# A change to a kernel

A Trainium2 kernel in raw Bass. Each change is traced through the code before it is run; then its result is given, and at the end why.

## The inputs

From the reference program:

~~~python
D_MODEL = 2048
BATCH = 1
SEQ = 256
DEPTH = 2
D_MIX = D_MODEL
GROUP_W = D_MIX // 4
EPS = 1e-6
ROPE_THETA = 10000.0
RET_HEADS = 4
RET_HD = GROUP_W // RET_HEADS
RET_CHUNK = 128
GLA_HEADS = 4
GLA_DK = GROUP_W // 2 // GLA_HEADS
GLA_DV = GROUP_W // GLA_HEADS
GLA_GATE_RANK = 16
GLA_TAU = 16.0
GLA_CHUNK = 64
POOL_GROUPS = 4
POOL_GW = GROUP_W // POOL_GROUPS
POOL_WINDOWS = (2, 4, 8, 16)
MLA_HEADS = 4
MLA_NOPE = 128
MLA_ROPE = 64
MLA_V = GROUP_W // MLA_HEADS
MLA_Q_RANK = D_MODEL // 4
MLA_KV_RANK = D_MODEL // 8
MLA_QBLOCK = 128
SPLIT_SIZES = (
    GROUP_W, GROUP_W, GROUP_W, GROUP_W,
    GLA_HEADS * GLA_DK, GLA_HEADS * GLA_DK, GROUP_W, GROUP_W,
    GLA_GATE_RANK, GLA_GATE_RANK,
    GROUP_W, GROUP_W,
    MLA_Q_RANK, MLA_KV_RANK, MLA_ROPE, GROUP_W,
)
IN_COLS = sum(SPLIT_SIZES)
kernel_name = "bidir_hybrid_headgroup_block"
_drawn_inputs = setup_inputs
def setup_inputs(seed: int = 0) -> dict:
    key = jax.random.key(seed)
    ks = jax.random.split(key, 20)
    f32 = jnp.float32
    def nrm(k, shape, scale):
        return jax.random.normal(k, shape, f32) * scale
    def gain(k, shape):
        return 1.0 + 0.02 * jax.random.normal(k, shape, f32)
    return {
        "x": jax.random.normal(ks[0], (BATCH, SEQ, D_MODEL), f32),
        "norm_g": gain(ks[1], (DEPTH, D_MODEL)),
        "w_in": nrm(ks[2], (DEPTH, D_MODEL, IN_COLS), D_MODEL ** -0.5),
        "ret_norm_g": gain(ks[3], (DEPTH, GROUP_W)),
        "gla_wa2_f": nrm(ks[4], (DEPTH, GLA_GATE_RANK, GLA_HEADS * GLA_DK), GLA_GATE_RANK ** -0.5),
        "gla_ba_f": nrm(ks[5], (DEPTH, GLA_HEADS * GLA_DK), 0.1),
        "gla_wa2_b": nrm(ks[6], (DEPTH, GLA_GATE_RANK, GLA_HEADS * GLA_DK), GLA_GATE_RANK ** -0.5),
        "gla_ba_b": nrm(ks[7], (DEPTH, GLA_HEADS * GLA_DK), 0.1),
        "gla_norm_g": gain(ks[8], (DEPTH, GROUP_W)),
        "pool_w": nrm(ks[9], (DEPTH, POOL_GROUPS, POOL_GW, POOL_GW), POOL_GW ** -0.5),
        "pool_scale": gain(ks[10], (DEPTH, GROUP_W)),
        "mla_q_norm_g": gain(ks[11], (DEPTH, MLA_Q_RANK)),
        "mla_wq_b": nrm(ks[12], (DEPTH, MLA_Q_RANK, MLA_HEADS * (MLA_NOPE + MLA_ROPE)), MLA_Q_RANK ** -0.5),
        "mla_kv_norm_g": gain(ks[13], (DEPTH, MLA_KV_RANK)),
        "mla_wkv_b": nrm(ks[14], (DEPTH, MLA_KV_RANK, MLA_HEADS * (MLA_NOPE + MLA_V)), MLA_KV_RANK ** -0.5),
        "mla_qk_norm_q": gain(ks[15], (DEPTH, MLA_NOPE + MLA_ROPE)),
        "mla_qk_norm_k": gain(ks[16], (DEPTH, MLA_NOPE + MLA_ROPE)),
        "w_out": nrm(ks[17], (DEPTH, D_MIX, D_MODEL), D_MIX ** -0.5),
    }
def setup_inputs(seed=0):
    import zlib
    import numpy as np
    out = dict(_drawn_inputs(seed))
    spreads = {}
    factors = {'ret_norm_g': 7.433,
     'gla_ba_f': 4.872,
     'gla_ba_b': 4.912,
     'gla_norm_g': 7.328,
     'pool_scale': 8.0,
     'mla_q_norm_g': 8.0,
     'mla_kv_norm_g': 8.0,
     'mla_qk_norm_q': 8.0,
     'mla_qk_norm_k': 8.0}
    for name, (base, spread) in spreads.items():
        noise = np.random.default_rng([zlib.crc32(name.encode()), seed]).standard_normal(out[name].shape)
        drawn = base * np.exp(spread * noise) if base else spread * noise
        out[name] = __import__('jax').numpy.asarray(drawn.astype(out[name].dtype))
    for name, factor in factors.items():
        out[name] = (out[name] * factor).astype(out[name].dtype)
    return out
~~~

## The kernel

This version passes the check below. Parts that the changes do not touch are left out, as marked.

~~~python
from contextlib import ExitStack
import concourse.bass as bass
from concourse import mybir
F32 = mybir.dt.float32
F32R = mybir.dt.float32r
I32 = mybir.dt.int32
U16 = mybir.dt.uint16
ALU = mybir.AluOpType
ACT = mybir.ActivationFunctionType
AX_X = mybir.AxisListType.X
P = 128
D_MODEL, SEQ, DEPTH = 2048, 256, 2
MT = SEQ // P
KT = D_MODEL // P
GROUP_W = D_MODEL // 4
HEADS = 4
# ... lines 17 to 31 left out
SLOT = {"D": 0, "B": GT, "A": 2 * GT, "C": 3 * GT}
STAGES = {}
for n_, w_ in (("mq", 512), ("lat", LAT_W), ("mg", 512), ("pv", 512), ("pg", 512), ("gqk", 512),
               ("gv", 512), ("gg", 512), ("rq", 512), ("rk", 512), ("rv", 512), ("rg", 512)):
    STAGES[n_] = (w_, "x", 0, KT, 2)
for i_ in range(2):
    STAGES[f"wq{i_}"] = (2 * QK_W, "y", SLOT["B"], Q_RANK // P, 2)
    STAGES[f"wkv{i_}"] = (512, "y", SLOT["A"], KV_RANK // P, 1)
for i_ in range(4):
    STAGES[f"out{i_}"] = (512, "y", 0, KT, 2)
ORDER = ([("mq", 8), ("lat", 8), ("mg", 8), ("pv", 2), ("wq0", 2), ("pv", 2), ("wq1", 2), ("pv", 2),
          ("wkv0", 2), ("pv", 1), ("wkv1", 2), ("pv", 1)]
         + [(n_, 8) for n_ in ("gqk", "gv", "gg", "rq", "rk", "rv", "rg", "pg")]
         + [("out0", 4), ("out1", 4), ("out0", 2), ("out1", 2), ("out0", 2), ("out1", 2), ("out2", 8), ("out3", 8)])
PAIR = {n_: i_ % 2 for i_, n_ in enumerate(
    ("mq", "lat", "mg", "pv", "gqk", "gv", "gg", "rq", "rk", "rv", "rg", "pg"))}
# ... lines 48 to 66 left out
for n_, w_ in (("ident", P), ("keep_f", P), ("keep_b", P),
               ("decay", HEADS * 3 * P), ("rcos", MT * HD // 2), ("rsin", MT * HD // 2),
               ("mcos", MT * ROPE // 2), ("msin", MT * ROPE // 2), ("mnsin", MT * ROPE // 2),
               ("edge", 2 * 4 * POOL_EDGE)):
    CONSTS[n_] = (nc_, w_)
    nc_ += w_
CONST_W = nc_
G_NORM, G_Y, G_QN, G_KVN, G_QK = 0, KT, 2 * KT, 2 * KT + 4, 2 * KT + 6
# ... lines 75 to 81 stand in the diff
class Signal:
    def __init__(self, sem, per_layer, primed, doubled=0, unit=1):
        self.sem, self.per_layer, self.primed, self.doubled, self.unit = sem, per_layer, primed, doubled, unit
    def at(self, l, n):
        extra = self.unit * self.doubled
        return self.sem, l * self.per_layer + (n + self.primed) + (extra if l else min(n, extra))
    def half(self, n):
        return self.sem, self.primed + (2 * n + 1) * self.unit
def build(nc, x_in, stream, mats_in, gains_in, consts_in, out):
    with ExitStack() as ctx:
# ... lines 92 to 115 left out
        la_all = sb("la_all", [P, 1024])
        sums_all = sb("sums_all", [P, 4 * (SEQ + 1)])
        stat = sb("stat", [P, 64])
        turned16 = sb("turned16", [P, 2 * GT, SEQ], U16)
# ... lines 120 to 123 left out
        def area(at, width, pattern=None, **sizes):
            v = work[:, at:at + width]
            return v.rearrange(pattern, **sizes) if pattern else v
        x_sq = area(4096, KT * SEQ, "p (k t) -> p k t", k=KT)
        blank = area(0, P)
        zq = area(0, 1024, "p (m c) -> p m c", m=MT)
# ... lines 130 to 143 left out
        before = area(0, 4 * (SEQ + 2 * POOL_EDGE), "p (g t) -> p g t", g=4)
        window = area(5184, 1024, "p (g t) -> p g t", g=4)
        zb = area(7424, 1024, "p (m a c) -> p m a c", m=MT, a=2)
# ... lines 147 to 161 left out
        v_a = area(6144, 1024, "p (m c) -> p m c", m=MT)
        def halves(words):
            return words.bitcast(U16).rearrange("p (m a c) -> p m a c", m=MT, a=2)
        gate0_row, gate1_row = (g[:].rearrange("p m c -> p (m c)") for g in (gate0, gate1))
        parts_q, parts_h, parts_r, parts_y = (halves(w) for w in (area(4096, 1024), gate1_row, la_all[:],
                                                                  area(2112, 1024)))
        whole_q, whole_r = area(5120, 1024), sums_all[:, 0:1024]
# ... lines 169 to 175 stand in the diff
        chunk_parts = (parts_y, mixed16, mixed16, parts_y)
        delta = whole_d
        cols, cols_d = iter(range(64)), iter(range(1728, 1792))
        def stats(n):
            at = [next(cols) for _ in range(n)][0]
            return stat[:, at:at + n]
        def stats_d(n):
            at = [next(cols_d) for _ in range(n)][0]
            return work[:, at:at + n]
        x_ms, x_rs = stats(MT), stats(MT)
# ... lines 186 to 236 left out
        yD_ready = signal("yD_ready", 8)
        parted, turned = signal("parted", PARTED["out3"]), signal("turned", 32 * len(TURNS))
        whole_ready = signal("whole_ready", len(TURNS))
        yTD_rounded, yTD_ready = signal("yTD_rounded", 4), signal("yTD_ready", 4)
        u_ready, pooled_ready = signal("u_ready", MT), signal("pooled_ready", 4)
        cm_filled, mixed_ready, yC_ready = signal("cm_filled", 2, primed=1), signal("mixed_ready", 2), signal("yC_ready", 1)
        yTC_rounded, yTC_ready = signal("yTC_rounded", 4), signal("yTC_ready", 4)
        zb_ready, v_b_ready = signal("zb_ready", MT), signal("v_b_ready", MT)
# ... lines 245 to 256 left out
        rq_turned, rk_turned = signal("rq_turned", 2), signal("rk_turned", 2)
# ... lines 258 to 284 left out
        def _(sp):
            def turn_by_dma(l, name, halves, m):
                steps = dict(TURNS)[name]
                sp.wait_ge(*parted.at(l, PARTED[name] - (steps - 1 - m if steps == 2 else 0)))
                if m == 0 and (l or name != "zq"):
                    sp.wait_ge(*whole_ready.at(l, TURN[name] - 1))
                if name in ("p0", "p1"):
                    sp.dma_start_transpose(turned_tile[:, m], halves[:, m]).then_inc(turned.sem, 16)
                else:
                    sp.dma_start_transpose(turned16[:, :, m * P:(m + 1) * P],
                                           halves[:, m].rearrange("p a c -> p (a c)")).then_inc(turned.sem, 16)
            for l in range(DEPTH):
                for j in range(GRANULES):
                    r = j % RING
                    if l == 0 and j < HALVED:
                        if j >= RING:
                            sp.wait_ge(*split[r].at(l, j // RING))
                        for i, sig in enumerate((x_loaded[j].sem, loaded[r].sem)):
                            sp.dma_start(xT[:, 2 * j + i, :], x_in[j // 2, :, 2 * (j % 2) + i]).then_inc(sig, 16)
# ... lines 304 to 312 stand in the diff
                        if j in (at, at + 1):
                            turn_by_dma(l, name, parts, j - at)
                    if l and j == 7:
                        for m in range(MT):
                            turn_by_dma(l - 1, "out3", chunk_parts[3], m)
                    sp.wait_ge(*split[r].at(l, j // RING))
                    sp.dma_start(raw[r][:], stream[l, j // RING, r]).then_inc(loaded[r].sem, 16)
# ... lines 320 to 328 left out
        def _(pe):
# ... lines 330 to 335 left out
            for l in range(DEPTH):
                pos = [0]
                def out_tile(j, t, slots, parts):
                    r = j % RING
                    into = bank[t]
                    for part in parts:
                        for i, slot in enumerate(slots):
                            at = slice(i * 512 + t * P, i * 512 + (t + 1) * P)
                            if part is lo:
# ... lines 345 to 353 left out
                    if lo in parts:
# ... lines 355 to 358 left out
                def last_chunk_granule(j, slots, first):
                    pe.wait_ge(*rounded[j % RING].at(l, j // RING + 1))
                    for t in range(4):
                        if first and t % 2 == 0:
                            pe.wait_ge(*parted.at(l, PARTED["out0"] + t))
# ... lines 364 to 367 left out
                def chunk_granule(j, c, slots):
# ... lines 369 to 372 left out
                    if slots[0] == 0:
                        pe.wait_ge(*(yA_ready.at(l, 8), mixed_ready.at(l, 2), taken[1].at(l, MT * PAIR_USES[1]),
                                     parted.at(l, PARTED["out0"]))[c])
# ... lines 376 to 391 left out
                def granules(upto):
                    for j in range(pos[0], upto):
# ... lines 394 to 408 left out
                        if first and name == "lat" and l:
                            pe.wait_ge(*parted.at(l - 1, PARTED["out2"]))
# ... lines 411 to 456 left out
                granules(12)
# ... lines 458 to 464 left out
                granules(20)
# ... lines 466 to 472 left out
                granules(25)
# ... lines 474 to 480 left out
                                              aT[rows].rearrange("p m t -> p (m t)"), start=True, stop=True)
                        if f:
                            mm.then_inc(la_filled.sem, 1)
                granules(47)
                pe.wait_ge(*q_turned.at(l, 1))
                turn(0, [qr[:, m, 2 * a:2 * a + 2, :].rearrange("p h c -> p (h c)") for a in range(2)
                         for m in range(MT)]).then_inc(tr_filled.sem, 1)
# ... lines 488 to 494 stand in the diff
                        if m == 0 and f == 0:
                            pe.wait_ge(*la_ready.at(l, 2))
                            pe.wait_ge(*qT_ready.at(l, 1))
                            pe.wait_ge(*kT_ready.at(l, 1))
                            pe.wait_ge(*qr_ready.at(l, 2))
                            pe.wait_ge(*kr_ready.at(l, 4))
                        for i, h in enumerate((2 * f, 2 * f + 1)):
                            acc = bank[b][:, i * SEQ:(i + 1) * SEQ]
                            q_hi = yT_hi[:, SLOT["B"] + h, m * P:(m + 1) * P]
                            q_lo = yT_lo[:, SLOT["B"] + h, m * P:(m + 1) * P]
                            k_hi, k_lo = yT_hi[:, SLOT["A"] + h, :], yT_lo[:, SLOT["A"] + h, :]
# ... lines 506 to 508 left out
                            nc.tensor.matmul(acc, yT_hi[:, SLOT["D"] + h, m * P:(m + 1) * P],
                                             yT_hi[:, SLOT["C"] + h, :], start=False, stop=False)
                            mm = nc.tensor.matmul(acc, yT_hi[:, SLOT["D"] + h, m * P:(m + 1) * P],
                                                  yT_lo[:, SLOT["C"] + h, :], start=False, stop=True)
                        mm.then_inc(sd_filled.sem, 1)
                scores_d(0)
                scores_d(1)
                def times_v(m):
                    for h in range(HEADS):
                        for j in range(MT):
                            mm = nc.tensor.matmul(bank[m][:, h * HD:(h + 1) * HD], probsT[m][:, h, j, :],
                                                  kv_sb[:, j, h, NOPE:NOPE + HD],
# ... lines 521 to 531 stand in the diff
                def scores_b(m):
                    for d in range(2):
                        for f in range(2):
                            for i in range(2):
                                rows = slice(64 * i, 64 * i + 64)
                                mm = nc.tensor.matmul(
                                    bank[(2 + 2 * m + i) % 4][:, (2 * d + f) * P:(2 * d + f + 1) * P],
                                    e_neg[rows, d, f, m * P:(m + 1) * P], q_heads[rows, d, f, m, :], start=True, stop=True)
# ... lines 540 to 543 left out
                pe.wait_ge(*yD_ready.at(l, 8))
                turn(0, [e_neg[:, d, f, d * P:(d + 1) * P] for d in range(2) for f in range(2)]
                     ).then_inc(kn_filled.sem, 1)
                granules(76)
# ... lines 548 to 558 left out
                granules(79)
# ... lines 560 to 571 left out
                granules(82)
# ... lines 573 to 581 left out
                granules(89)
# ... lines 583 to 588 left out
                granules(94)
                for h in range(HEADS):
# ... lines 591 to 596 left out
                    q_at, k_at = SLOT["A"] + h, SLOT["C"] + h
# ... lines 598 to 603 left out
                granules(98)
# ... lines 605 to 623 left out
                granules(GRANULES)
        @block.scalar
        def _(act):
# ... lines 627 to 629 left out
            for l in range(DEPTH):
                pos, step = [0], [0]
                gains = gains_all[:, l * GAIN_W:(l + 1) * GAIN_W]
                def splits(upto):
                    for j in range(pos[0], upto):
                        r = j % RING
                        act.wait_ge(*loaded[r].at(l, 16 * (j // RING + 1)))
                        act.wait_ge(*multiplied[r].at(l, j // RING))
                        per, width = len(PLAN[j][1]), STAGES[PLAN[j][0]][0]
                        cut = [t[r][:].rearrange("p (i n) -> p i n", i=2)[:, 0:per, 0:width] for t in (hi, raw)]
                        nc.scalar.activation(cut[0], cut[1], ACT.Copy).then_inc(rounded[r].sem, 1)
                    assert pos[0] <= upto
                    pos[0] = upto
# ... lines 643 to 648 left out
                def take(name, dst, rs, ready, func=ACT.Copy, cols=512):
                    stage_done(name)
                    a = PAIR[name]
                    for m in range(MT):
                        nc.scalar.activation(dst(m), pair[a][m][:, 0:cols], func,
                                             scale=rs[:, m:m + 1]).then_inc(ready.sem, 1)
                    act.wait_ge(*ready.at(l, take_n[name]))
                    for m in range(MT):
                        act.sem_inc(taken[a].sem, 1)
                take_n = {"mq": 2, "lat": 2, "mg": 2, "wq0": 2, "wq1": 4, "wkv0": 2, "wkv1": 4, "pv": 2,
                          "pg": 6, "gqk": 2, "gv": 2, "gg": 4, "rq": 2, "rk": 2, "rv": 2, "rg": 2}
                def round_tiles(f0, filled, rounded_, dst, b0, gain, n_banks=2, slot0=0):
                    for f in range(n_banks):
                        act.wait_ge(*filled.at(l, f0 + f + 1))
                        for i in range(2):
                            kt = 2 * f + i
                            nc.scalar.activation(dst[:, slot0 + kt, :], bank[(b0 + f) % 4][:, i * SEQ:(i + 1) * SEQ],
                                                 ACT.Copy, scale=gains[:, gain + kt:gain + kt + 1]
                                                 ).then_inc(rounded_.sem, 1)
                def round_whole(words, n, rounded_, slot, gain):
                    act.wait_ge(*whole_ready.at(l, TURN[n]))
                    for kt in range(GT):
                        nc.scalar.activation(yT_hi[:, slot + kt, :], words[:, kt * SEQ:(kt + 1) * SEQ], ACT.Copy,
                                             scale=gains[:, gain + kt:gain + kt + 1]
                                             ).then_inc(rounded_.sem, 1)
                def join(words, name):
                    act.wait_ge(*turned.at(l, 32 * TURN[name]))
                    nc.scalar.activation(words.bitcast(U16).rearrange("p (t a) -> p a t", a=2),
                                         turned16[:].rearrange("p (a k) t -> p a (k t)", a=2), ACT.Copy
                                         ).then_inc(whole_ready.sem, 1)
                def round_tile(kt):
                    nc.scalar.activation(xT_hi[:, kt, :], xT[:, kt, :], ACT.Copy,
# ... lines 681 to 685 left out
                def round_halves(j):
                    assert pos[0] == j
                    r = j % RING
                    for i in range(2):
# ... lines 690 to 697 left out
                        nc.scalar.activation(hi[r][:, half], raw[r][:, half], ACT.Copy).then_inc(rounded[r].sem, 1)
# ... lines 699 to 702 left out
                if l == 0:
                    act.wait_ge(cleared.sem, 1)
                    nc.scalar.activation(table_loader[:, 0:1], minus_half[:, 0:1], ACT.Copy)
# ... lines 706 to 720 left out
                take("mq", lambda m: zq[:, m, :], x_rs, zq_ready)
                splits(17)
                for m in range(MT):
                    nc.scalar.activation(gate0[:, m, :], zq[:, m, :], ACT.Square,
                                         accum_out=lq_sq[:, m:m + 1]).then_inc(lq_squared.sem, 1)
                splits(20)
                take("lat", lambda m: zlat[:, m, :], x_rs, zlat_ready, cols=LAT_W)
# ... lines 728 to 734 left out
                round_whole(whole_q, "zq", lqT_rounded, SLOT["B"], G_QN)
                splits(23)
                round_tiles(0, lk_filled, lkT_rounded, yT_hi, 2, G_KVN, n_banks=1, slot0=SLOT["A"])
                act.wait_ge(*aT_filled.at(l, 1))
                act.wait_ge(cleared.sem, 4)
                for d in range(2):
                    nc.scalar.activation(aT[64 * d + WA_ROW:64 * d + 64].rearrange("p m t -> p (m t)"),
                                         bank[3][WA_ROW:64, 0:SEQ], ACT.Copy).then_inc(aT_ready.sem, 1)
# ... lines 743 to 746 left out
                take("mg", lambda m: gate0[:, m, :], x_rs, gate0_ready, func=ACT.Silu)
# ... lines 748 to 756 left out
                take("wq0", lambda m: q_sb[:, m, 0:2, :].rearrange("p h c -> p (h c)"), lq_rs, q_ready, cols=2 * QK_W)
# ... lines 758 to 761 left out
                take("wq1", lambda m: q_sb[:, m, 2:4, :].rearrange("p h c -> p (h c)"), lq_rs, q_ready, cols=2 * QK_W)
# ... lines 763 to 768 left out
                act.wait_ge(*lk_rs_ready.at(l, 1))
                take("wkv0", lambda m: kv_sb[:, m, 0:2, :].rearrange("p h c -> p (h c)"), lk_rs, kv_ready)
                splits(41)
                take("wkv1", lambda m: kv_sb[:, m, 2:4, :].rearrange("p h c -> p (h c)"), lk_rs, kv_ready)
                for m in range(MT):
                    splits(41 + m)
                    act.wait_ge(*q_sq_read.at(l, 2))
# ... lines 776 to 783 stand in the diff
                                     whole_h.rearrange("p (h t) -> p h t", h=HEADS), ACT.Copy,
                                     scale=gains[:, G_QK:G_QK + 1]).then_inc(qT_rounded.sem, 1)
# ... lines 786 to 792 stand in the diff
                act.wait_ge(*tr_filled.at(l, 1))
                for i in range(2):
                    nc.scalar.activation(rotary(SLOT["D"], i, i), bank_rows(0, i), ACT.Copy).then_inc(qr_rounded.sem, 1)
                splits(50)
                act.wait_ge(*tr_filled.at(l, 2))
                for i in range(2):
                    for half in (i, 1 - i):
                        nc.scalar.activation(rotary(SLOT["C"], i, half), bank_rows(1, i), ACT.Copy
                                             ).then_inc(kr_rounded.sem, 1)
                splits(51)
                join(whole_k, "k")
                act.wait_ge(*whole_ready.at(l, TURN["k"]))
# ... lines 805 to 811 stand in the diff
                        act.wait_ge(*top_ready.at(l, n + 1))
                        for i in range(2):
                            h = 2 * f + i
                            at = m * HEADS + h
# ... lines 816 to 823 stand in the diff
                def decays(d):
                    act.wait_ge(*rel_ready.at(l, d + 1))
# ... lines 826 to 840 stand in the diff
                take("rq", lambda m: gate1[:, m, :], x_rs, z_rq_ready)
                splits(75)
                act.wait_ge(*kn_filled.at(l, 1))
                nc.scalar.activation(k_dec[:].rearrange("p d c -> p (d c)"), bank[0][:], ACT.Copy
                                     ).then_inc(k_dec_ready.sem, 1)
                splits(78)
                act.wait_ge(*e_mid_ready.at(l, 1))
                act.wait_ge(*kv_filled.at(l, 1))
                for d in range(2):
                    for a in range(2):
                        nc.scalar.activation(state[:, d, a, :], bank[1][:, (2 * d + a) * HD:(2 * d + a + 1) * HD],
                                             ACT.Copy, scale=e_mid[:, d, a, 0:1]).then_inc(state_ready.sem, 1)
                splits(80)
                act.wait_ge(*k_b_ready.at(l, 2))
                join(whole_d, "D")
                round_whole(whole_d, "D", yTD_rounded, SLOT["D"], G_Y + SLOT["D"])
# ... lines 857 to 867 left out
                take("rk", lambda m: z_rk[:, m, :], x_rs, z_rk_ready)
                splits(90)
                take("rv", lambda m: v_a[:, m, :], x_rs, v_a_ready)
                splits(91)
                act.wait_ge(*whole_ready.at(l, TURN["rq"]))
                nc.scalar.activation(yT_hi[:, SLOT["A"]:SLOT["A"] + HEADS, :],
                                     whole_r.rearrange("p (h t) -> p h t", h=HEADS), ACT.Copy
                                     ).then_inc(qa_rounded.sem, 1)
                splits(92)
                for f in range(2):
                    act.wait_ge(*ak_filled.at(l, f + 1))
                    nc.scalar.activation(yT_hi[:, SLOT["C"] + 2 * f:SLOT["C"] + 2 * f + 2, :],
                                         bank[2 + f][:].rearrange("p (h t) -> p h t", h=2), ACT.Copy
                                         ).then_inc(ka_rounded.sem, 1)
                splits(97)
                join(whole_b, "B")
                round_whole(whole_b, "B", yTB_rounded, SLOT["B"], G_Y + SLOT["B"])
# ... lines 885 to 891 left out
                take("rg", lambda m: gate1[:, m, :], x_rs, gate1_ready, func=ACT.Silu)
                splits(101)
                for m in range(MT):
                    act.wait_ge(*cm_filled.at(l, m + 1))
                    nc.scalar.activation(mixed[:, m * 512:(m + 1) * 512], bank[2 + m][:], ACT.Copy
                                         ).then_inc(mixed_ready.sem, 1)
                splits(106)
                act.wait_ge(*parted.at(l, PARTED["B"]))
                take("pg", lambda m: gate0[:, m, :], x_rs, gate0_ready, func=ACT.Silu)
                splits(109)
                round_whole(whole_a, "A", yTA_rounded, SLOT["A"], G_Y + SLOT["A"])
                splits(114)
                round_whole(whole_c, "C", yTC_rounded, SLOT["C"], G_Y + SLOT["C"])
# ... lines 905 to 907 left out
        def _(dve):
# ... lines 909 to 913 left out
            for l in range(DEPTH):
# ... lines 915 to 923 left out
                def splits(upto):
                    for j in range(pos[0], upto):
                        split_granule(l, j)
                    assert pos[0] <= upto
                    pos[0] = upto
# ... lines 929 to 941 left out
                def part(words, ready, n, parts):
                    dve.wait_ge(*ready.at(l, n))
                    nc.vector.tensor_copy(parts, words.bitcast(U16).rearrange("p (m c a) -> p m a c", m=MT, a=2)
                                          ).then_inc(parted.sem, 1)
                def join(words, n):
                    dve.wait_ge(*turned.at(l, 32 * TURN[n]))
                    nc.vector.tensor_copy(words.bitcast(U16).rearrange("p (t a) -> p a t", a=2),
                                          turned16[:].rearrange("p (a k) t -> p a (k t)", a=2)
                                          ).then_inc(whole_ready.sem, 1)
# ... lines 951 to 981 left out
                def part_chunk(l, c):
                    j = END[f"out{c}"] - 1
                    dve.wait_ge(*multiplied[j % RING].at(l, j // RING + 1))
                    for m in range(MT):
                        nc.vector.tensor_copy(chunk_parts[c][:, m], chunk_banks(c)[m][:].bitcast(U16).rearrange(
                            "p (c a) -> p a c", a=2)).then_inc(parted.sem, 1)
                def fold_chunk(l, c):
                    dve.wait_ge(*turned.at(l, 32 * TURN[f"out{c}"]))
                    nc.vector.tensor_copy(delta.bitcast(U16).rearrange("p (t a) -> p a t", a=2),
                                          turned16[:].rearrange("p (a k) t -> p a (k t)", a=2)).then_inc(whole_ready.sem, 1)
                    dve.wait_ge(*whole_ready.at(l, TURN[f"out{c}"]))
# ... lines 993 to 1023 left out
                part(area(0, 1024), zq_ready, MT, parts_q)
# ... lines 1025 to 1028 left out
                join(whole_q, "zq")
# ... lines 1030 to 1033 left out
                lo_whole(whole_q, lqT_rounded, lqT_ready, SLOT["B"], G_QN)
                splits(23)
                lo_tiles(lkT_rounded, lkT_ready, yT_hi, yT_lo, 2, G_KVN, n_banks=1, slot0=SLOT["A"])
# ... lines 1037 to 1049 left out
                for m in range(MT):
                    splits(35 + m)
                    dve.wait_ge(*q_ready.at(l, 4))
                    nc.vector.tensor_copy(parts_h[:, m].rearrange("p a (h c) -> p a h c", h=HEADS),
                                          q_sb[:, m, :, 0:NOPE].bitcast(U16).rearrange("p h (c a) -> p a h c", a=2)
                                          ).then_inc(parted.sem, 1)
                for m in range(MT):
                    splits(38 + m)
                    dve.wait_ge(*q_squared.at(l, m + 1))
                    nc.vector.tensor_reduce(q_sq[:, m * HEADS:(m + 1) * HEADS],
                                            sq_q[m].rearrange("p (h c) -> p h c", h=HEADS), AX_X, ALU.add
# ... lines 1061 to 1069 stand in the diff
                    return bcast(rope_tab[:, which, part].rearrange("p m (o c) -> p m o c", o=1), 2, n)
                chained(nc.vector.tensor_tensor(qr[:], q_sb[:, :, :, NOPE:], table(0, 0, HEADS), ALU.mult))
                for a in range(2):
                    chained(nc.vector.tensor_tensor(
                        rot_d[:, :, :, a * half:(a + 1) * half],
                        q_sb[:, :, :, NOPE + (1 - a) * half:NOPE + (2 - a) * half],
                        table(0, 1, HEADS)[:, :, :, a * half:(a + 1) * half], ALU.mult))
                nc.vector.tensor_tensor(qr[:], qr[:], rot_d[:], ALU.add).then_inc(q_turned.sem, 1)
# ... lines 1078 to 1090 left out
                at = slice(SLOT["B"], SLOT["B"] + HEADS)
# ... lines 1092 to 1100 left out
                                                    rope_tab[:, 1, 1, :, a * half:(a + 1) * half], ALU.mult))
                chained(nc.vector.tensor_tensor(kpe[:], kpe[:], kpe_x[:], ALU.add))
                splits(45)
                dve.wait_ge(*k_rs_ready.at(l, 1))
                nc.vector.tensor_tensor(kv_sb[:, :, :, 0:NOPE], kv_sb[:, :, :, 0:NOPE], bcast(per_head(k_rs), 3, NOPE),
                                        ALU.mult).then_inc(k_scaled.sem, 1)
                nc.vector.tensor_tensor(kr[:], bcast(kpe[:].rearrange("p m (o c) -> p m o c", o=1), 2, HEADS),
                                        bcast(per_head(k_rs), 3, ROPE), ALU.mult).then_inc(k_turned.sem, 1)
# ... lines 1109 to 1116 stand in the diff
                        nc.vector.tensor_tensor_scan(sums[:, d, f, 1:SEQ + 1], gate, gate, 0.0, ALU.add, ALU.bypass
                                                     ).then_inc(summed.sem, 1)
                splits(49)
                dve.wait_ge(*qr_rounded.at(l, 2))
                for i in range(2):
                    nc.vector.tensor_tensor(rotary(SLOT["D"], i, 1 - i), bank_rows(0, i),
                                            rotary(SLOT["D"], i, i).bitcast(F32), ALU.subtract
# ... lines 1124 to 1126 left out
                for i in range(2):
                    for half in (i, 1 - i):
                        nc.vector.tensor_tensor(rotary(SLOT["C"], i, half, yT_lo), bank_rows(1, i),
                                                rotary(SLOT["C"], i, i).bitcast(F32), ALU.subtract
                                                ).then_inc(kr_ready.sem, 1)
                splits(52)
                dve.wait_ge(*kT_rounded.at(l, 1))
                at = slice(SLOT["A"], SLOT["A"] + HEADS)
                nc.vector.scalar_tensor_tensor(
# ... lines 1136 to 1143 stand in the diff
                        dve.wait_ge(*sd_filled.at(l, n + 1))
                        at = slice(2 * n, 2 * n + 2)
                        chained(nc.vector.tensor_reduce(top[:, at], bank[(2 + n) % 4][:].rearrange("p (h j) -> p h j", h=2),
                                                        AX_X, ALU.max))
                        nc.vector.scalar_tensor_tensor(out=neg_top[:, at], in0=top[:, at], scalar=-1.0, in1=q_rs[:, at],
                                                       op0=ALU.mult, op1=ALU.mult).then_inc(top_ready.sem, 1)
                def part_probs(m):
# ... lines 1151 to 1162 stand in the diff
                    nc.vector.tensor_tensor(la[:, d, :].rearrange("p (f m t) -> p f m t", f=2, m=MT),
                                            sums[:, d, :, 1 - d:1 - d + SEQ].rearrange("p f (m t) -> p f m t", m=MT),
                                            bcast(middles[:, d].rearrange("p f (m o) -> p f m o", o=1), 3, P),
# ... lines 1166 to 1174 stand in the diff
                        at = slice(h * HD, (h + 1) * HD)
                        tile = bank[2 + h % 2][:, (2 * b + h // 2) * HD:(2 * b + h // 2 + 1) * HD] if spread else bank[b][:, at]
# ... lines 1177 to 1192 stand in the diff
                    for i in range(2):
                        chained(nc.vector.tensor_tensor_scan(
# ... lines 1195 to 1212 stand in the diff
                    ends = window[:, :, at:at + POOL_EDGE]
                    chained(nc.vector.tensor_tensor(ends, ends, edge[:, e], ALU.mult))
                for g, w in enumerate(POOL_WINDOWS):
                    nc.vector.scalar_tensor_tensor(out=pooledT[:, g, :], in0=window[:, g, :], scalar=1.0 / w,
                                                   in1=whole_u[:, g * SEQ:(g + 1) * SEQ], op0=ALU.mult,
                                                   op1=ALU.subtract).then_inc(pooled_ready.sem, 1)
# ... lines 1219 to 1234 stand in the diff
                        if m:
                            dve.wait_ge(*score_b_ready.at(l, i + 1))
                        nc.vector.tensor_tensor(
                            picked[i].bitcast(I32),
                            bank[(2 + 2 * m + i) % 4][:].rearrange("p (d f t) -> p d f t", d=2, f=2).bitcast(I32),
                            bcast(keep_bits[:].rearrange("p d (o t) -> p d o t", o=1), 2, 2), ALU.bitwise_and
                            ).then_inc(picked_ready.sem, 1)
# ... lines 1242 to 1262 left out
                def turn_sum(rot, turned):
                    ra = rot[:].rearrange("p (m h) (a c) -> p (m h) a c", m=MT, a=2)
                    tb = rot_a[:].rearrange("p (m h) (a c) -> p (m h) a c", m=MT, a=2)
                    for a, op in enumerate((ALU.subtract, ALU.add)):
                        nc.vector.tensor_tensor(ra[:, :, a, :], ra[:, :, a, :], tb[:, :, a, :], op
                                                ).then_inc(turned.sem, 1)
                splits(76)
                dve.wait_ge(*z_rq_ready.at(l, MT))
                turn_cos(gate1, rq_rot)
                splits(77)
                turn_sin(gate1)
                splits(78)
                pick(0)
# ... lines 1276 to 1281 stand in the diff
                splits(83)
                lo_whole(whole_d, yTD_rounded, yTD_ready, SLOT["D"], G_Y + SLOT["D"])
                splits(84)
                for m in range(MT):
                    head_squares(sq_b, m, ob_squared, o_sq_read)
                dve.wait_ge(*o_sq_read.at(l, 2))
                mean_square(o_sq, o_ms, HD, ob_ms_ready)
# ... lines 1289 to 1307 left out
                join(whole_r, "rq")
                splits(90)
                part(gate0_row, yB_ready, 8, parts_y)
                splits(91)
                dve.wait_ge(*qa_rounded.at(l, 1))
                at = slice(SLOT["A"], SLOT["A"] + HEADS)
# ... lines 1314 to 1316 left out
                lo_heads(ka_rounded, kT_a_ready, 2, SLOT["C"])
# ... lines 1318 to 1333 left out
                lo_whole(whole_b, yTB_rounded, yTB_ready, SLOT["B"], G_Y + SLOT["B"])
# ... lines 1335 to 1339 left out
                part(gate1_row, yA_ready, 8, parts_y)
# ... lines 1341 to 1343 left out
                nc.vector.tensor_tensor(gate0_row, mixed, gate0_row, ALU.mult).then_inc(yC_ready.sem, 1)
                splits(108)
                join(whole_a, "A")
                dve.wait_ge(*whole_ready.at(l, TURN["A"]))
                part(gate0_row, yC_ready, 1, parts_y)
                splits(110)
                lo_whole(whole_a, yTA_rounded, yTA_ready, SLOT["A"], G_Y + SLOT["A"])
                splits(113)
                join(whole_c, "C")
                splits(115)
                lo_whole(whole_c, yTC_rounded, yTC_ready, SLOT["C"], G_Y + SLOT["C"])
# ... lines 1355 to 1388 left out
        def _(pool):
# ... lines 1390 to 1396 left out
            for l in range(DEPTH):
# ... lines 1398 to 1402 left out
                rsqrt(x_ms, x_rs, x_ms_ready, x_rs_ready)
# ... lines 1404 to 1429 left out
        at, w = CONSTS[name]
# ... lines 1431 to 1460 left out
def lay_out(a):
    import numpy as np
    widths = (512, 512, 512, 512, 256, 256, 512, 512, 16, 16, 512, 512, 512, 256, 64, 512)
    names = ("rq", "rk", "rv", "rg", "gq", "gk", "gv", "gg", "af", "ab", "pv", "pg", "mq", "mkv", "mkr", "mg")
    at = dict(zip(names, np.cumsum((0,) + widths[:-1])))
    wide = dict(zip(names, widths))
    parts = {"lat": ("mkv", "af", "ab", "mkr"), "gqk": ("gq", "gk")}
    y_rows = [g * GROUP_W for g in (3, 1, 0, 2)]
    stream = np.zeros((DEPTH, GRANULES, P, 2, 512), np.float32)
    for l in range(DEPTH):
        for name, (width, src, base, n_slots, per) in STAGES.items():
# ... lines 1472 to 1478 left out
            else:
                w = np.concatenate([a["w_in"][l][:, at[n]:at[n] + wide[n]] for n in parts.get(name, (name,))], axis=1)
# ... lines 1481 to 1516 left out
~~~

## The check

Each version is built for the chip and then run in the instruction-level simulator with its race detector on. The run must end, and the outputs must be finite and agree with the reference within bounds. A version can fail by a data race, a semaphore race, a deadlock, NaN or inf, wrong values, a read of memory that it has not written, or a refusal by the build. The simulator fills memory that was never written with NaN and refuses most reads of bytes that still belong to an earlier tile. The race detector takes semaphore waits and drains, with what follows from them, as order. Queue order serves between TensorE's matmuls and transposes, except in the row-tile case below; on another engine it does not order a compute instruction's write after an earlier compute instruction's read, whatever the distance. It also counts as data races, when nothing orders them, two engines on one PSUM bank and 32-partition quadrant, reads included; two matmuls from different row tiles of one tiling mode into one bank and quadrant; and two Pool instructions in which different Q7 cores both read or both write the same 16 partitions, the cores being counted from each operand's start partition. A wait on an engine's compute instruction covers its earlier compute instructions. Most reads of SBUF or PSUM bytes last written under another tensor's name are refused, padding included.

## Change 1, to the kernel above

~~~diff
--- before.py
+++ after.py
@@ -75,7 +75,7 @@
 GAIN_W = 2 * KT + 8
 M_POOL, M_WA, M_ROPE = 0, GROUP_W, 2 * GROUP_W
 MAT_W = 2 * GROUP_W + 2 * ROPE
-TURNS = (("zq", 1), ("q", 2), ("u", 1), ("k", 2), ("p0", 1), ("p1", 1), ("zb", 1), ("D", 1), ("rq", 1), ("B", 1), ("A", 1), ("C", 1),
+TURNS = (("zq", 1), ("q", 2), ("k", 2), ("u", 1), ("p0", 1), ("p1", 1), ("zb", 1), ("D", 1), ("rq", 1), ("B", 1), ("A", 1), ("C", 1),
          ("out0", 2), ("out1", 2), ("out2", 2), ("out3", 2))
 TURN = {n_: i_ + 1 for i_, (n_, _) in enumerate(TURNS)}
 PARTED = {n_: sum(k_ for _, k_ in TURNS[:i_ + 1]) for i_, (n_, _) in enumerate(TURNS)}
@@ -169,7 +169,6 @@
         whole_u = q_heads[:].rearrange("p d f m t -> p (d f m t)")
         whole_h, whole_k, whole_z = whole_u, area(2304, 1024), sums_all[:, 0:1024]
         probs_parts = [w.bitcast(U16).rearrange("p (a c) -> p a c", a=2) for w in (gate1_row, area(6400, 1024))]
-        parts_k = halves(area(6400, 1024))
         whole_d, whole_b, whole_a, whole_c = sums_all[:, 0:1024], la_all[:], gate1_row, gate0_row
         mixed = area(4160, 1024)
         mixed16 = mixed.bitcast(U16).rearrange("p (m a c) -> p m a c", m=MT, a=2)
@@ -304,9 +303,9 @@
                             sp.dma_start(raw[r][:, i * 512:(i + 1) * 512],
                                          stream[l, j // RING, r, :, i * 512:(i + 1) * 512]).then_inc(sig, 16)
                         continue
-                    for name, at, parts in (("zq", 20, parts_q), ("q", 39, parts_h), ("u", 45, parts_h),
-                                            ("k", 48, parts_k), ("p0", 57, probs_parts[0]),
-                                            ("p1", 60, probs_parts[1]), ("zb", 66, parts_h), ("D", 70, parts_y), ("rq", 85, parts_r),
+                    for name, at, parts in (("zq", 20, parts_q), ("q", 41, parts_h), ("k", 51, parts_h),
+                                            ("u", 56, parts_h), ("p0", 61, probs_parts[0]),
+                                            ("p1", 65, probs_parts[1]), ("zb", 69, parts_h), ("D", 79, parts_r), ("rq", 85, parts_r),
                                             ("B", 94, parts_y), ("A", 108, parts_y), ("C", 113, parts_y),
                                             ("out0", 124, chunk_parts[0]), ("out1", 127, chunk_parts[1]),
                                             ("out2", 134, chunk_parts[2])):
@@ -488,7 +487,7 @@
                 pe.wait_ge(*k_turned.at(l, 1))
                 turn(1, [kr[:, m, 2 * a:2 * a + 2, :].rearrange("p h c -> p (h c)") for a in range(2)
                          for m in range(MT)]).then_inc(tr_filled.sem, 1)
-                granules(51)
+                granules(52)
                 def scores_d(m):
                     for f in range(2):
                         b = (2 + 2 * m + f) % 4
@@ -521,11 +520,11 @@
                                                   start=(h == 0 and j == 0), stop=(h == 3 and j == 1),
                                                   skip_group_check=True)
                     mm.then_inc(pv_done.sem, 1)
-                granules(59)
+                granules(60)
                 pe.wait_ge(*probs_ready.at(l, 8))
                 pe.wait_ge(*whole_ready.at(l, TURN["p0"]))
                 times_v(0)
-                granules(62)
+                granules(63)
                 pe.wait_ge(*whole_ready.at(l, TURN["p1"]))
                 times_v(1)
                 granules(73)
@@ -776,8 +775,6 @@
                     nc.scalar.activation(sq_k[m].rearrange("p (h c) -> p h c", h=HEADS),
                                          kv_sb[:, m, :, 0:NOPE], ACT.Square).then_inc(k_squared.sem, 1)
                 take("pv", lambda m: u[:, m, :], x_rs, u_ready)
-                nc.scalar.activation(parts_h, area(6400, 1024).bitcast(U16).rearrange("p (m c a) -> p m a c", m=MT, a=2),
-                                     ACT.Copy).then_inc(parted.sem, 1)
                 splits(43)
                 act.wait_ge(*whole_ready.at(l, TURN["q"]))
                 nc.scalar.activation(yT_hi[:, SLOT["B"]:SLOT["B"] + HEADS, :],
@@ -786,7 +783,7 @@
                 splits(46)
                 act.wait_ge(*k_scaled.at(l, 1))
                 for m in range(MT):
-                    nc.scalar.activation(parts_k[:, m].rearrange("p a (h c) -> p a h c", h=HEADS),
+                    nc.scalar.activation(parts_h[:, m].rearrange("p a (h c) -> p a h c", h=HEADS),
                                          kv_sb[:, m, :, 0:NOPE].bitcast(U16).rearrange("p h (c a) -> p a h c", a=2),
                                          ACT.Copy).then_inc(parted.sem, 1)
                 splits(49)
@@ -805,7 +802,8 @@
                 nc.scalar.activation(yT_hi[:, SLOT["A"]:SLOT["A"] + HEADS, :],
                                      whole_k.rearrange("p (h t) -> p h t", h=HEADS), ACT.Copy,
                                      scale=gains[:, G_QK + 1:G_QK + 2]).then_inc(kT_rounded.sem, 1)
-                splits(55)
+                splits(56)
+                take("gqk", lambda m: zb[:, m].rearrange("p a c -> p (a c)"), x_rs, zb_ready)
                 for m in range(MT):
                     for f in range(2):
                         n = 2 * m + f
@@ -816,8 +814,7 @@
                             nc.scalar.activation(probs[:, m, h, :], bank[(2 + n) % 4][:, i * SEQ:(i + 1) * SEQ],
                                                  ACT.Exp, bias=neg_top[:, at:at + 1], scale=q_rs[:, at:at + 1],
                                                  accum_out=p_sum[:, at:at + 1]).then_inc(probs_ready.sem, 1)
-                take("gqk", lambda m: zb[:, m].rearrange("p a c -> p (a c)"), x_rs, zb_ready)
-                splits(58)
+                splits(60)
                 act.wait_ge(*mid_ready.at(l, 1))
                 nc.scalar.activation(e_mid[:].rearrange("p d f o -> p (d f o)"), sum_mid[:].rearrange("p d f o -> p (d f o)"),
                                      ACT.Exp, scale=1.0 / GLA_TAU).then_inc(e_mid_ready.sem, 1)
@@ -826,15 +823,15 @@
                     for dst, sign in ((e_pos, 1.0 - 2.0 * d), (e_neg, 2.0 * d - 1.0)):
                         nc.scalar.activation(dst[:, d].rearrange("p f t -> p (f t)"), la[:, d, :], ACT.Exp,
                                              scale=sign / GLA_TAU).then_inc(e_ready.sem, 1)
-                splits(63)
+                splits(65)
                 act.wait_ge(*turned.at(l, 32 * TURN["p1"]))
                 take("gv", lambda m: v_b[:, m, :], x_rs, v_b_ready)
-                splits(64)
+                splits(66)
                 act.wait_ge(*pv_done.at(l, 2))
                 decays(0)
-                splits(65)
+                splits(67)
                 decays(1)
-                splits(67)
+                splits(74)
                 act.wait_ge(*parted.at(l, PARTED["D"]))
                 take("gg", lambda m: gate0[:, m, :], x_rs, gate0_ready, func=ACT.Silu)
                 splits(74)
@@ -1061,9 +1058,8 @@
                                             ).then_inc(q_sq_read.sem, 1)
                 dve.wait_ge(*q_sq_read.at(l, 2))
                 nc.vector.tensor_scalar(q_ms, q_sq, QK_W * EPS, None, ALU.add).then_inc(q_ms_ready.sem, 1)
-                splits(40)
+                splits(41)
                 join(whole_h, "q")
-                splits(41)
                 dve.wait_ge(*tabs_ready.at(l, 6))
                 half = ROPE // 2
                 def table(which, part, n):
@@ -1109,8 +1105,6 @@
                 chained(nc.vector.memset(sums[:, :, :, 0:1], 0.0))
                 for d in range(2):
                     splits(46 + d)
-                    if d:
-                        join(whole_u, "u")
                     dve.wait_ge(*la_ready.at(l, d + 1))
                     for f in range(2):
                         gate = la[:, d, f * SEQ:(f + 1) * SEQ]
@@ -1136,8 +1130,9 @@
                     out=yT_lo[:, at, :], in0=whole_k.rearrange("p (h t) -> p h t", h=HEADS),
                     scalar=gains[:, G_QK + 1:G_QK + 2], in1=yT_hi[:, at, :].bitcast(F32),
                     op0=ALU.mult, op1=ALU.subtract).then_inc(kT_ready.sem, 1)
+                part(area(6400, 1024), u_ready, MT, parts_h)
                 dve.wait_ge(*q_rs_ready.at(l, 1))
-                splits(54)
+                splits(55)
                 for m in range(MT):
                     for f in range(2):
                         n = 2 * m + f
@@ -1151,12 +1146,13 @@
                     dve.wait_ge(*probs_ready.at(l, 4 * m + 4))
                     nc.vector.tensor_copy(probs_parts[m], probs[:, m].rearrange("p h j -> p (h j)").bitcast(U16)
                                           .rearrange("p (c a) -> p a c", a=2)).then_inc(parted.sem, 1)
-                splits(56)
+                join(whole_u, "u")
+                splits(57)
                 part_probs(0)
-                splits(57)
+                splits(58)
                 part_probs(1)
                 chained(nc.vector.reciprocal(p_inv, p_sum))
-                splits(58)
+                splits(59)
                 middles = sums[:, :, :, GLA_MID:GLA_MID + P + 1:P]
                 for d in range(2):
                     dve.wait_ge(*summed.at(l, 2 * d + 2))
@@ -1166,9 +1162,9 @@
                                             ALU.subtract).then_inc(rel_ready.sem, 1)
                 nc.vector.tensor_tensor(sum_mid[:], middles[:, :, :, 1:2], middles[:, :, :, 0:1], ALU.subtract
                                         ).then_inc(mid_ready.sem, 1)
-                splits(59)
+                splits(61)
                 join(probsT[0].rearrange("p h j t -> p (h j t)"), "p0")
-                splits(60)
+                splits(62)
                 part(area(7424, 1024), zb_ready, MT, parts_h)
                 def gated(b, y, m, scales, ready, spread=False):
                     for h in range(HEADS):
@@ -1177,16 +1173,15 @@
                         nc.vector.scalar_tensor_tensor(
                             out=y[:, m, at], in0=tile, scalar=scales[:, m * HEADS + h:m * HEADS + h + 1],
                             in1=y[:, m, at], op0=ALU.mult, op1=ALU.mult).then_inc(ready.sem, 1)
-                splits(61)
+                splits(64)
                 dve.wait_ge(*gate0_ready.at(l, MT))
                 dve.wait_ge(*pv_done.at(l, 1))
                 gated(0, gate0, 0, p_inv, yD_ready)
-                splits(62)
+                splits(65)
                 join(probsT[1].rearrange("p h j t -> p (h j t)"), "p1")
-                splits(64)
+                splits(67)
                 dve.wait_ge(*pv_done.at(l, 2))
                 gated(1, gate0, 1, p_inv, yD_ready)
-                part(gate0_row, yD_ready, 8, parts_y)
                 chained(nc.vector.memset(before[:, :, 0:POOL_EDGE + 1], 0.0))
                 def running_sums(f):
                     dve.wait_ge(*whole_ready.at(l, TURN["u"]))
@@ -1195,18 +1190,16 @@
                             before[:, 2 * f + i, POOL_EDGE + 1:POOL_EDGE + 1 + SEQ],
                             whole_u[:, (2 * f + i) * SEQ:(2 * f + i + 1) * SEQ], whole_u[:, 0:SEQ], 0.0,
                             ALU.add, ALU.bypass))
-                splits(65)
                 running_sums(0)
-                splits(66)
+                splits(68)
                 running_sums(1)
-                splits(67)
                 chained(nc.vector.tensor_copy(before[:, :, POOL_EDGE + 1 + SEQ:],
                                               bcast(before[:, :, POOL_EDGE + SEQ:POOL_EDGE + SEQ + 1], 2, POOL_EDGE - 1)))
                 for g, w in enumerate(POOL_WINDOWS):
                     late, early = POOL_EDGE + w // 2, POOL_EDGE - w // 2
                     chained(nc.vector.tensor_tensor(window[:, g, :], before[:, g, late:late + SEQ],
                                                     before[:, g, early:early + SEQ], ALU.subtract))
-                splits(68)
+                splits(69)
                 join(whole_z, "zb")
                 edge = const("edge").rearrange("p (e g t) -> p e g t", e=2, g=4)
                 for e, at in enumerate((0, SEQ - POOL_EDGE)):
@@ -1219,16 +1212,18 @@
                 dve.wait_ge(*e_ready.at(l, 4))
                 dve.wait_ge(*pooled_ready.at(l, 4))
                 for d in range(2):
-                    splits(69 + d)
+                    splits(70 + d)
                     nc.vector.scalar_tensor_tensor(
                         out=q_heads[:, d].rearrange("p f m t -> p (f m t)"), in0=whole_z[:, 0:512], scalar=GLA_DK ** -0.5,
                         in1=e_pos[:, d].rearrange("p f t -> p (f t)"), op0=ALU.mult, op1=ALU.mult
                         ).then_inc(q_b_ready.sem, 1)
-                splits(71)
+                splits(72)
                 for d in range(2):
                     nc.vector.tensor_tensor(e_neg[:, d].rearrange("p f t -> p (f t)"), whole_z[:, 512:1024],
                                             e_neg[:, d].rearrange("p f t -> p (f t)"), ALU.mult
                                             ).then_inc(k_b_ready.sem, 1)
+                splits(73)
+                part(gate0_row, yD_ready, 8, parts_r)
                 def pick(m):
                     for i in range(2):
                         dve.wait_ge(*sb_filled.at(l, 2 * m + i + 1))
@@ -1276,6 +1271,7 @@
                 splits(79)
                 turn_sum(rq_rot, rq_turned)
                 splits(80)
+                dve.wait_ge(*turned.at(l, 32 * TURN["D"]))
                 part(area(0, 1024), rq_turned, 2, parts_r)
                 splits(81)
                 pick(1)
~~~

### Trace

1. The hunks in order.
   - `TURNS`: `k` moves ahead of `u`. TURN becomes zq1 q2 k3 u4 p0 5 p1 6 zb7 D8 rq9, and PARTED becomes 1, 3, 5, 6, 7, 8, 9, 10, 11.
   - `parts_k` (area 6400) goes. The SP table becomes q 41, k 51 (from `parts_h`), u 56, p0 61, p1 65, zb 69, D 79 (from `parts_r`, on `la_all`).
   - PE: `granules` 51→52, 59→60, 62→63.
   - ACT: the u halving goes, k is halved into `parts_h`, the gqk take moves before the Exp loop, and the splits move later (the gg take from 67 to 74).
   - DVE: q joins after `splits(41)`. u is halved after `kT_ready` and joined before `part_probs(0)`. p0, p1 and zb shift. D is halved into `parts_r` at 73. A wait on `turned` D is added before the rq halving.

2. `ORDER` gives these granules: pv ends at 39, gqk 40–47, gv 48–55, gg 56–63, rq 64–71, rk 72–79. Each name in the SP table makes two DMAs, at `at` and `at + 1`, 16 each, which matches `32 * TURN[...]`. The pairs 41/42, 51/52, 56/57, 61/62, 65/66, 69/70, 79/80 and 85/86 do not overlap. `RING` is left out. Four fits the old `granules(51)` beside `splits(55)`: granule 54 needs 50 multiplied. Four is used below for arithmetic.

3. Can the wrong producer meet a `parted` count? q raises it to 3 on DVE. ACT halves k only after `whole_ready` for q (value 2), so 4 and 5 are k. DVE halves u after `kT_rounded`, which follows the join of k, so 6 is u. Then p0, p1, zb, D and rq all come from DVE in that order: 7, 8, 9, 10, 11. `whole_ready` goes q (DVE) 2, k (ACT) 3, u (DVE) 4, and each follows a `turned` wait whose DMA waited for the previous join. No semaphore race appears. All transposes stay on SP, so there is one stream.

4. `parts_h` is `gate1_row`, now reused four times, then `probs_parts[0]` and zb.
   - k over q: ACT writes k after `whole_ready.at(l, TURN["q"])`, whose join waited `turned` 64. The q DMAs have read.
   - u over k: DVE passed `kT_rounded`, hence `turned` 96.
   - p0 over u: `join(whole_u, "u")` stands before `part_probs(0)`.
   - zb over p0: `join(probsT[0]...)` at 61 precedes the zb halving at 62.
   - rq's `gate1` take over zb: ACT first waits `parted` for D, raised after DVE's join of zb.

   Each one closes on a semaphore.

5. Does u survive in 6400–7423 until its later read? The write of `parts_k` there is gone. `probs_parts[1]` is next, on DVE, where queue order alone does not protect an earlier read. `part_probs(1)` waits `probs_ready` 8; ACT raised that after `top_ready`, which DVE raised after the u halving. The wait covers the read. u's bytes come from ACT's pv take, awaited by `u_ready`. Other views in the left-out lines cannot be inspected.

6. `whole_u` shares `q_heads` with `whole_h`. The join of u overwrites `whole_h`, which ACT and DVE read for q. DVE raised `parted` for u after its own low-part pass; SP waits on it and DVE waits on `turned` u, so both reads precede the write. `running_sums` waits `whole_ready` u, and the `q_heads` writes wait `pooled_ready`.

7. Is there a deadlock around k and u? ACT does `splits(51)`, then joins k. The second k DMA follows load 51, which needs split 47. DVE, heading for `splits(52)`, has reached 50, so it goes. ACT then rounds 51 to 55; granule 55 needs 51 multiplied, and PE does 51 in `granules(52)`, before `scores_d` needs `kT_ready`. Load 55 needs split 51, which DVE makes before waiting `kT_rounded`. SP at 56 waits `parted` u, and DVE raises it before `splits(55)`. The second u DMA follows load 56, needing split 52, which DVE has at 55. It all closes.

8. The early gqk take writes 7424–8447 before any `top_ready` wait. Could an earlier DVE reader be unordered? With a ring of four, loaded 55 follows split 51, so all DVE work before `splits(52)` is ordered. Later DVE reads before the Exp use `whole_k` (2304–3327), u (6400–7423), the `stats_d` columns (1728–1791), tensors outside `work` and banks. `probs` cannot share these words: the old take came before `part_probs` without waiting for it, and that code passed. Granule 56 (gg, pair 0) then finds gqk taken. PE runs 56–59 in `granules(60)`.

9. The p0/p1 section. ACT `splits(60)` needs 55 multiplied. DVE `splits(61)` needs 60 rounded, which needs 56, inside `granules(60)`. The join of p0 releases `times_v(0)`, then PE does 60–62. ACT's granule 64 needs 60, and DVE `splits(65)` needs 64 rounded. The second p1 DMA follows load 65, needing split 61, which DVE has by then. The join of p1 releases `times_v(1)`; `splits(66)` and `splits(67)` need 61 and 62. No cycle.

10. The gg take after `splits(74)`: PE inside `granules(73)` would stop at granule 72 (rk, pair 0) until gg is taken. ACT's granule 73 needs only 69, and rq's 64–71 need gv, already taken. DVE reaches 73 needing 72 rounded and 68 multiplied; `e_ready` 4 comes from ACT before `splits(74)`. DVE then halves D, ACT takes gg, and PE goes on to `scores_b`. The take overwrites `gate0` after `parted` 10, so the D read is protected.

11. `parts_r` is `la_all`. ACT's `decays` read `la`; DVE waited `e_ready` 4 before the D halving, so those reads are done. The rq halving waits `turned` 256 (the layer-0 count) before rewriting `la_all`. SP's second D DMA follows load 79, needing split 75; DVE is at 80, and ACT at `splits(80)` needs 75 multiplied, within `granules(76)`. The D join writes `sums_all` after `k_b_ready`. Whether another view of `la_all` lives between 73 and 80 is in left-out lines.

12. Was an ordering lost with the old D halving ahead of the memset of `before`? The memset follows `pv_done` 2, which rests on DVE's join of p1 and both `times_v`. It does not touch `gate0`, so nothing is lost. The new DVE halvings are the same uint16 SBUF copies with 1024-word shapes. The Trainium skill's VectorE page states that the automatic DRAIN does not make a same-engine read-after-write safe; `part` has its `ready` wait.

13. No fault is found in the printed lines. The riskiest new access is D waiting in `la_all` from 73 to 80, closed by `dve.wait_ge(*turned.at(l, 32 * TURN["D"]))` on one side and `e_ready` 4 on the other. Unseen aliases of `la_all` or area 6400 leave a data race as the main remaining risk. The forecast is a pass.

Verdict before the run: it passes the check (chance of passing: 77 in 100).

### Result

The version passed the check. It also gave the right result on a Trainium2 chip.

## Why change 1 passed

A near version failed with a data race:

~~~text
RaceCondition: Single-core race (core 0)
WRITE(la_all) without proper synchronization with prior op READ(la_all) that updates turned to 256, but this WRITE only waited on turned >= 240. The prior op is SDMA packets on HWDGE queue of SP (qSPDynamicHW) engines 0,1,2,3,4,5,6,7,8,9,10,11,12,13,14,15 (#119 on engine 0).
Prior Instruction I-270 :  SP DmaTransposeAnt wait:S[parted]>=10 out=[dt.uint16@turned16_set+128:[[2048, 128], [256, 8], [1, 128]]] in=[dt.uint16@la_all_set+1024:[[2048, 128], [1, 1024]]] tile_src_rows=16 tile_src_cols=128  update:S[turned]+=16
[cut]
~~~

From that version to this one:

~~~diff
--- before.py
+++ after.py
@@ -804,4 +804,5 @@
                                      scale=gains[:, G_QK + 1:G_QK + 2]).then_inc(kT_rounded.sem, 1)
                 splits(56)
+                take("gqk", lambda m: zb[:, m].rearrange("p a c -> p (a c)"), x_rs, zb_ready)
                 for m in range(MT):
                     for f in range(2):
@@ -814,5 +815,4 @@
                                                  ACT.Exp, bias=neg_top[:, at:at + 1], scale=q_rs[:, at:at + 1],
                                                  accum_out=p_sum[:, at:at + 1]).then_inc(probs_ready.sem, 1)
-                take("gqk", lambda m: zb[:, m].rearrange("p a c -> p (a c)"), x_rs, zb_ready)
                 splits(60)
                 act.wait_ge(*mid_ready.at(l, 1))
@@ -1272,4 +1272,5 @@
                 turn_sum(rq_rot, rq_turned)
                 splits(80)
+                dve.wait_ge(*turned.at(l, 32 * TURN["D"]))
                 part(area(0, 1024), rq_turned, 2, parts_r)
                 splits(81)
~~~

The easiest place to break is the new use of `la_all` through `parts_r`. DVE writes D's halves with `part(gate0_row, yD_ready, 8, parts_r)`, two SP transposes read them, and DVE then writes rq's halves into the same bytes. Before the change D was halved into `parts_y`, so separate buffers kept the two apart.

Now `dve.wait_ge(*turned.at(l, 32 * TURN["D"]))` orders them. `TURN["D"]` is 8, so layer 0 waits for 256, the count after both D transposes.

The near version lacks that line. Its message names I-270, which waits `parted` 10 = `PARTED["D"]` and reads `la_all_set+1024`, the second half. It raises `turned` to 256, while the write had waited only for 240, that is 224 through zb plus 16 for D's first half. The writing instruction is cut from the message, but it is likely rq's halving. ACT's join does wait for 256, yet DVE meets what follows it only after the halving: at `splits(81)` if, as the trace takes it, a split waits for ACT's rounding, and at `lo_whole(whole_d, ...)` at the latest.

The deciding rule comes from the message and the Trainium skill's DMA page: a transfer's full completion count shows that it is done, an intermediate value does not. The moved gqk take does not touch `la_all`; it was not run apart from the wait.

The trace in hindsight. Step 11 decided it, and step 13 named the right access and the right line; the near version's message confirms the 256.

Step 4 is false in a count: "now reused four times, then `probs_parts[0]` and zb". The printed lines give q, k and u, three uses, and then p0 and zb, five in all. Its pairwise orderings hold.

Steps 2, 7, 8, 9, 10 and 11 took the ring as four, which is a guess since `RING` is left out. Step 6's low-part pass for q rests on left-out lines. Steps 5 and 11 left other views of area 6400 and of `la_all` open. The simulator pass settles those doubts for the checker, and the right result on the chip shows no harm in that run.

To carry over. When a change moves a DMA's source into a buffer that a later step rewrites, check that the rewriting engine waits for the full completion count of every transfer reading it, the second half included, or for something that follows such a wait or otherwise proves those reads done.
